# A change to a kernel

A Trainium2 kernel in raw Bass. Each change is traced through the code before it is run; then its result is given, and at the end why.

## The inputs

From the reference program:

~~~python
D_MODEL = 2048
BATCH = 1
SEQ = 128
DEPTH = 1
DEC_BATCH = 1
DEC_SEQ = 512
PAST_LEN = 256
GRID_W = 64
Q_BLOCK = 128
ROPE_THETA = 10000.0
EPS = 1e-6
H_A = 8
DK_A = 64
DV_A = 2 * DK_A
H_B = 8
KV_B = 2
DH_B = 128
G_B = H_B // KV_B
A_Q = H_A * 2 * DK_A
A_K = H_A * 2 * DK_A
A_V = H_A * DV_A
A_G = H_A * DV_A
B_Q = H_B * DH_B
B_K = KV_B * DH_B
B_V = KV_B * DH_B
B_G = H_B * DH_B
D_IN = A_Q + A_K + A_V + A_G + B_Q + B_K + B_V + B_G
D_MIX = A_V + B_Q
SPLIT_POINTS = [int(s) for s in np.cumsum([A_Q, A_K, A_V, A_G, B_Q, B_K, B_V])]
kernel_name = "hymba_diff_gqa_diffusion_step"
_drawn_inputs = setup_inputs
def setup_inputs(seed: int = 0) -> dict:
    key = jax.random.key(seed)
    ks = jax.random.split(key, 24)
    f = jnp.float32
    nrm = lambda k, s: jax.random.normal(k, s, f)
    d = D_MODEL
    return {
        "x_prompt": nrm(ks[0], (BATCH, SEQ, d)),
        "x_sample": nrm(ks[1], (DEC_BATCH, DEC_SEQ, d)),
        "cache_diff_k": nrm(ks[2], (DEC_BATCH, DEPTH, PAST_LEN, H_A, 2 * DK_A)),
        "cache_diff_v": nrm(ks[3], (DEC_BATCH, DEPTH, PAST_LEN, H_A, DV_A)),
        "cache_gqa_k": nrm(ks[4], (DEC_BATCH, DEPTH, PAST_LEN, KV_B, DH_B)),
        "cache_gqa_v": nrm(ks[5], (DEC_BATCH, DEPTH, PAST_LEN, KV_B, DH_B)),
        "c": nrm(ks[6], (DEC_BATCH, d)),
        "c_ctx": nrm(ks[7], (d,)),
        "w_ada": nrm(ks[8], (DEPTH, d, 3 * d)) * (0.5 * d ** -0.5),
        "b_ada": nrm(ks[9], (DEPTH, 3 * d)) * 0.02,
        "g_norm": 1.0 + 0.05 * nrm(ks[10], (DEPTH, d)),
        "w_in": nrm(ks[11], (DEPTH, d, D_IN)) * d ** -0.5,
        "lam_q1": nrm(ks[12], (DEPTH, H_A, DK_A)) * 0.1,
        "lam_k1": nrm(ks[13], (DEPTH, H_A, DK_A)) * 0.1,
        "lam_q2": nrm(ks[14], (DEPTH, H_A, DK_A)) * 0.1,
        "lam_k2": nrm(ks[15], (DEPTH, H_A, DK_A)) * 0.1,
        "subln_g": 1.0 + 0.05 * nrm(ks[16], (DEPTH, DV_A)),
        "q_norm_g": 1.0 + 0.05 * nrm(ks[17], (DEPTH, DH_B)),
        "k_norm_g": 1.0 + 0.05 * nrm(ks[18], (DEPTH, DH_B)),
        "w_out": nrm(ks[19], (DEPTH, D_MIX, d)) * D_MIX ** -0.5,
        "g_final": 1.0 + 0.05 * nrm(ks[20], (d,)),
    }
def setup_inputs(seed=0):
    import zlib
    import numpy as np
    out = dict(_drawn_inputs(seed))
    spreads = {}
    factors = {'cache_diff_k': 2.778,
     'cache_gqa_k': 8.0,
     'cache_gqa_v': 8.0,
     'lam_q1': 6.767,
     'lam_k1': 6.133,
     'lam_q2': 8.0,
     'lam_k2': 8.0,
     'subln_g': 8.0,
     'q_norm_g': 8.0}
    for name, (base, spread) in spreads.items():
        noise = np.random.default_rng([zlib.crc32(name.encode()), seed]).standard_normal(out[name].shape)
        drawn = base * np.exp(spread * noise) if base else spread * noise
        out[name] = __import__('jax').numpy.asarray(drawn.astype(out[name].dtype))
    for name, factor in factors.items():
        out[name] = (out[name] * factor).astype(out[name].dtype)
    return out
~~~

## The kernel

This version passes the check below. Parts that the changes do not touch are left out, as marked.

~~~python
import math
from contextlib import ExitStack
import numpy as np
import concourse.bass as bass
from concourse import mybir
F32 = mybir.dt.float32
F32R = mybir.dt.float32r
ALU = mybir.AluOpType
ACT = mybir.ActivationFunctionType
AX_X = mybir.AxisListType.X
P = 128
D_MODEL = 2048
KT = D_MODEL // P
TILES = 5
LAT = 4
PAST = 2
NKEY = (LAT + PAST) * P
H_A, DK_A = 8, 64
H_B, KV_B, DH = 8, 2, 128
# ... lines 20 to 22 left out
GRID_W = 64
# ... lines 24 to 28 left out
G_IT = 1
D_IT = G_IT + H_B // 2
OUT_IT = D_IT + H_A
# ... lines 32 to 58 left out
SEG_OF = [g for g, (it, k0, k1) in enumerate(SEGMENTS) for s in range(k0, k1)]
# ... lines 60 to 77 left out
STEPS = {
    1: [("O", -1)], 3: [("QK", 0)], 4: [("S", 0)], 5: [("S", 1)], 6: [("T", 0)], 7: [("S", 2), ("V", 0)],
    8: [("T", 1)], 9: [("S", 3), ("V", 1)], 10: [("T", 2)], 11: [("S", 4), ("V", 2)], 12: [("T", 3)],
    13: [("V", 3)], 14: [("T", 4)], 15: [("V", 4)],
}
STEPS_D = {s: work for s, work in STEPS.items() if s != 3}
STEPS_D[2] = [("QK", 0)]
LAST_STEPS = dict(STEPS_D)
LAST_STEPS[10] = [("T", 2), ("S", 4)]
LAST_STEPS[11] = [("V", 2), ("T", 3)]
LAST_STEPS[12] = [("V", 3), ("T", 4)]
# ... lines 89 to 92 left out
def group_kind(a):
    return "KV" if a == KV_IT else "G" if a < D_IT else "D"
def heads(a):
    return 2 if group_kind(a) == "G" else 1
def steps_at(it, s):
# ... lines 98 to 100 left out
    if it == KV_IT + 1:
        return [("QK", KV_IT, 0)] if s == KV_QK_STEP else []
    for kind, t in (LAST_STEPS if it == OUT_IT else STEPS_D if group_kind(it - 1) == "D" else STEPS).get(s, []):
        a = it - 1
        if kind == "O":
            a, t = a + t, 0
        if not 0 <= a < OUT_IT or (group_kind(a) == "KV" and kind != "QK"):
            continue
        if kind == "O" and group_kind(a) == "G":
            continue
        out.append((kind, a, t))
        if kind == "V" and group_kind(a) == "G":
            out.append(("GT", a, t))
    return out
def banks_of(kind, a, t):
    g = group_kind(a)
    if kind == "QK":
        return 4 if g == "KV" else 3
    if kind == "S":
        return (3 if g == "D" else 4) if t else 2
    if kind == "T":
        return (2 if t else 1) * (2 if g == "G" and t else 1)
    if kind == "O":
        return 2
    return 1
def parts_of(kind, a, t):
    if kind == "S" and group_kind(a) == "D":
        return 1
    return banks_of(kind, a, t)
def v_first(steps):
    return [kind for kind, *_ in steps][:2] == ["V", "T"]
def pieces_at(it, s):
    flat = [(*step, part) for step in steps_at(it, s) for part in range(parts_of(*step))]
    out = [[] for _ in range(TILES)]
    if it == OUT_IT and s in LAST_PLACES:
        for piece, place in zip(flat, LAST_PLACES[s]):
            out[place].append(piece)
        return out
    for i, piece in enumerate(flat):
        if len(flat) > TILES:
            out[i * TILES // len(flat)].append(piece)
        elif piece[0] in ("V", "GT"):
            out[TILES - 1 if s < KT - 1 else 1 + i].append(piece)
        else:
            out[i].append(piece)
    return out
def gate_unit(cc, k):
    return (cc - 1) * (KT // 4) + k // 4
GATE_PLACES = {1: [(1, s) for s in GATE_LATE], 2: [(1, 12), (1, 13)] + [(2, s) for s in GATE_LATE[:6]],
# ... lines 150 to 156 stand in the diff
    GATE_SUMS[(_it, _s)] = (0, [_k])
    if _k + 1 < KT:
        GATE_LOADS[divmod(KT * _it + _s + 1, KT)] = [(0, _k + 1)]
GATE_LOADS[(G_IT + 1, 1)] = [(0, 0)]
GATE_SUM_AT[(D_IT + 1, 0)] = GATE_ROWS_AT[(D_IT + 1, 0)] = GATE_OUT_AT[(D_IT + 1, 3)] = 0
for _cc in range(1, OUTS):
    _it = OUT_IT + _cc
    for _i, (_p, _s) in enumerate(GATE_PLACES[_cc]):
        GATE_SUMS[(OUT_IT + _p, _s)] = (_cc, [2 * _i, 2 * _i + 1])
    for _q, (_p, _s) in enumerate(GATE_LOAD_AT[_cc]):
        GATE_LOADS.setdefault((OUT_IT + _p, _s), []).append((_cc, _q))
    GATE_SUM_AT[(_it, GATE_OUT[_cc])] = GATE_ROWS_AT[(_it, GATE_OUT[_cc])] = GATE_OUT_AT[(_it, GATE_OUT[_cc] + 1)] = _cc
ADA_SLOTS = {2: [20, 22, 25, 29, 32, 35], 3: [38 + 4 * e for e in range(8)], 4: [70 + 3 * e for e in range(8)]}
OPEN_ADA = {5: [(1, 0)], 9: [(1, 1)], 11: [(1, 2)], 15: [(2, 0)], 18: [(2, 1)]}
OPEN_HT_ADA = {2: (1, 3)}
OPEN_COLS = 13
ADA_PIECES, MOD_AT = {}, {}
for _c, _slots in ADA_SLOTS.items():
    for _e, _i in enumerate(_slots):
        ADA_PIECES.setdefault(_i, []).append(("ADA", _c, _e + ADA_LOADS[_c] - len(_slots)))
    ADA_PIECES.setdefault(_slots[-1] + (1 if _c == 2 else 2), []).append(("COLS", _c, 0))
    MOD_AT[_slots[-1] // TILES] = _c
H_AT, _q = {}, 0
for _k in range(ADA_FIRST[2], KT):
    _c = max(c for c in range(BLOCKS) if ADA_FIRST[c] <= _k)
    _q = max([_q + 1] + [q for q, c in MOD_AT.items() if c == _c])
    H_AT[_q] = _k
def count_turns():
    first, place, used = {}, [], [0] * (RING + TILES)
    def take(key, banks):
        first[key] = len(place)
        for b in banks:
            place.append((b, used[b]))
            used[b] += 1
    take("VEC", [2])
    def block(c):
        take(("ADA", c), [c % 2])
        take(("COLS", c), [c % 2])
    for i in range(len(FIRST_TILES) * HT_GROUPS):
        take(("HT", i), [RING + i % TILES])
    for i, (g, t) in enumerate((g, t) for g in range(HT_GROUPS) for t in LATER_TILES):
        take(("HT", HT_GROUPS * t + g), [(RING + 3, RING + 4, 2)[i % 3]])
    for c in range(BLOCKS):
        block(c)
    b = 0
    for it in range(ITS):
        for s in range(KT):
            if (it, s) in GATE_SUM_AT:
                take(("GATE", GATE_SUM_AT[(it, s)]), [0])
            for step in steps_at(it, s):
                if step[0] == "QK":
                    b = 0
                n = banks_of(*step)
                if step[:2] == ("QK", KV_IT):
# ... lines 211 to 215 left out
TURN, PLACE = count_turns()
HT_USES = [sum(PLACE[TURN[("HT", i)]][0] == RING + t for i in range(TILES * HT_GROUPS)) for t in range(TILES)]
def build(nc, x_prompt, x_sample, cache_diff_k, cache_diff_v, cache_gqa_k, cache_gqa_v, c, c_ctx, w_ada,
# ... lines 219 to 235 left out
    at = [(nc.sbuf_base + 31) // 32 * 32]
# ... lines 237 to 261 left out
    q_hi, q_lo, k_hi, k_lo, v_hl = ([] for _ in range(5))
    for i in range(2):
        attn = (("q_hi", q_hi, [P, TILES * P]), ("q_lo", q_lo, [P, TILES * P]), ("k_hi", k_hi, [P, NKEY + P]),
# ... lines 265 to 275 left out
    lam_raw = [place(f"lam_raw{i}", [P, 2, H_A * DK_A], F32, start)[0] for i, start in enumerate((r1, pt0))]
# ... lines 277 to 299 left out
    gate_acc1, e0 = place("gate_acc1", [P, 2, NCOL], F32, e0)
    assert e0 <= e
    rs0 = region(4 * 2 * TILES * P)
    row_st, _ = place("row_st", [P, 2, TILES * P], F32, rs0)
    gate_b, _ = place("gate_b", [P, 2, NCOL], F32, rs0)
    rope_a = new("rope_a", [P, 2, LAT, DK_A // 2])
    rope_b = new("rope_b", [P, 2, LAT, DH // 2])
    ident = new("ident", [P, P])
    gate_sel = new("gate_sel", [P, 2, 2])
    norms = new("norms", [P, 3, DH])
    ada_rows = new("ada_rows", [P, 512])
    vec = new("vec", [P, 96])
    cs = new("cs", [P, 32])
    mod_a = new("mod_a", [P, KT, 2])
    mod_b = new("mod_b", [P, KT, 2])
    lam = new("lam", [P, 4, H_A])
    small = new("small", [P, 6, TILES, 2])
    stat = new("stat", [P, 2, 16])
    half = new("half", [P, 16])
    ssq = new("ssq", [P, TILES, 4])
    nmax, den, rden, fac, ms, rstd = (small[:, i] for i in range(6))
    mod_sum = small[:, :, :, :].rearrange("p a t c -> p (a t c)")
    with ExitStack() as ctx:
        z_ps = ctx.enter_context(nc.psum_tensor("z_ps", [P, TILES, NCOL], F32))
        ring = [ctx.enter_context(nc.psum_tensor(f"ring{b}", [P, 512], F32)) for b in range(RING)]
        banks = ring + [z_ps[:, t, :] for t in range(TILES)]
        def sem(name):
            return ctx.enter_context(nc.semaphore(name))
        x_in = [sem(f"x_in{t}") for t in range(TILES)]
        vec_in, lam_in, rope_in, norm_in = sem("vec_in"), sem("lam_in"), sem("rope_in"), sem("norm_in")
        ada_in = [sem(f"ada_in{b}") for b in range(ADA_RING)]
        raw_in = [sem(f"raw_in{b}") for b in range(RAW_RING)]
        raw_first = [sem(f"raw_first{b}") for b in range(RAW_RING)]
        ada_used = sem("ada_used")
        id_set = sem("id_set")
        ring_set = sem("ring_set")
        cs_step, cs_ready, mod_ready = sem("cs_step"), sem("cs_ready"), sem("mod_ready")
        x_sq, x_rstd, x_hat = sem("x_sq"), sem("x_rstd"), sem("x_hat")
        h_mod, h_hi, h_lo = sem("h_mod"), sem("h_hi"), sem("h_lo")
        w_hi_done, w_lo_done = sem("w_hi_done"), sem("w_lo_done")
        tile_done, z_full, z_free = sem("tile_done"), sem("z_full"), sem("z_free")
        bank_full = [sem(f"bank_full{b}") for b in range(RING + TILES)]
        bank_free = [sem(f"bank_free{b}") for b in range(RING + TILES)]
        act_chain, dve_chain, pool_chain = sem("act_chain"), sem("dve_chain"), sem("pool_chain")
        kv_in = sem("kv_in")
        qk_ready = sem("qk_ready")
        qk_hi_done = sem("qk_hi_done")
        q_twice = sem("q_twice")
        v_hi_done, v_lo_done = sem("v_hi_done"), sem("v_lo_done")
        sq_ready, zr_ready, zn_ready = sem("sq_ready"), sem("zr_ready"), sem("zn_ready")
        g_exp, g_one, g_inv, g_ready = sem("g_exp"), sem("g_one"), sem("g_inv"), sem("g_ready")
        max_ready, exp_done, p_ready = sem("max_ready"), sem("exp_done"), sem("p_ready")
        pt_hi_done = sem("pt_hi_done")
        o_part, o_sq, o_rstd, og_ready = sem("o_part"), sem("o_sq"), sem("o_rstd"), sem("og_ready")
        gr_ready = sem("gr_ready")
        row_out, row_in = ([sem(f"row_{w}{b}") for b in range(2)] for w in ("out", "in"))
        o_hi_done, o_lo_done = sem("o_hi_done"), sem("o_lo_done")
        state_out = sem("state_out")
        lam_ready = sem("lam_ready")
        gate0_in, gate_in = sem("gate0_in"), [sem(f"gate_in{b}") for b in range(2)]
        gate_summed, gate_bias, gate_out = sem("gate_summed"), sem("gate_bias"), sem("gate_out")
        sel_set = sem("sel_set")
        gate_b_in, x_add_in, gf_in = sem("gate_b_in"), sem("x_add_in"), sem("gf_in")
        y_add, y_sq, y_weighted, y_rstd = sem("y_add"), sem("y_sq"), sem("y_weighted"), sem("y_rstd")
        y_left, y_right, y_out = sem("y_left"), sem("y_right"), sem("y_out")
        def wait_full(eng, n):
            b, i = PLACE[n]
            eng.wait_ge(bank_full[b], i + 1)
        def wait_free(eng, n):
            b, i = PLACE[n]
            eng.wait_ge(bank_free[b], i + 1)
        def RB(n):
            return banks[PLACE[n][0]]
        def free_sem(n):
            return bank_free[PLACE[n][0]]
        def wait_tile(eng, q):
            g = SEG_OF[q]
            if seg_end(q):
                eng.wait_ge(z_full, TILES * (g + 1))
            else:
                eng.wait_ge(tile_done, q + 1 - g)
        def in_tokens(q):
            return len(ORDER) - W_LAST <= q < len(ORDER) - W_RING
        def w_of(q):
            if in_tokens(q):
                return [x[:, q % W_RING, 0:NCOL] for x in (xt_hi, xt_lo)]
            return [w[:, q % W_RING, :] for w in (w_hi, w_lo)]
        def part_of(it):
            return zs if it == KV_IT else part_g
        def linker(eng, s):
            n = [0]
            def link(ins):
                n[0] += 1
                ins.then_inc(s, 1)
                eng.wait_ge(s, n[0])
# ... lines 395 to 400 left out
        def qk_parts(a):
            n = TURN[("QK", a, 0)]
            g = group_kind(a)
            S, C = LAT * P, PAST * P
            if g == "D":
                return [(n, 0, S, q_hi[0][:, 0:S], q_lo[0][:, 0:S], True),
                        (n + 1, 0, S, k_hi[0][:, 0:S], k_lo[0][:, 0:S], True),
                        (n + 2, 0, C + P, k_hi[0][:, S:S + C + P], k_lo[0][:, S:S + C + P], False),
                        (n + 2, C + P, P, q_hi[0][:, S:S + P], q_lo[0][:, S:S + P], True)]
# ... lines 410 to 412 left out
            return [(n + c, 0, S, q_hi[c][:, 0:S], q_lo[c][:, 0:S], True) for c in range(2)] + \
                [(n + 2, P * c, P, q_hi[c][:, S:S + P], q_lo[c][:, S:S + P], c == 1) for c in range(2)]
        LOW, HIGH = slice(0, DK_A), slice(DK_A, P)
        HALVES = (LOW, HIGH)
        def qk_halves(a):
            n = TURN[("QK", a, 0)]
# ... lines 419 to 421 left out
        def t_parts(a, t):
            n = TURN[("T", a, t)]
# ... lines 424 to 429 left out
        for it_ in range(ITS):
            for s_ in range(KT):
                for kind_, a_, t_ in steps_at(it_, s_):
                    if kind_ == "T":
# ... lines 434 to 447 left out
        STATE_DONE = [32 * (1 + max(0, a - D_IT + 1)) for a in range(OUT_IT)]
        KV_LOADED = [32 * (1 + max(0, a - D_IT + 1)) for a in range(OUT_IT)]
# ... lines 450 to 452 left out
        def zs_free(eng, it):
# ... lines 454 to 457 left out
            wait_free(eng, TURN[("QK", it - 1, 0)] + banks_of("QK", it - 1, 0) - 1)
# ... lines 459 to 471 left out
        def load_w(eng, j):
# ... lines 473 to 477 left out
            if D_IT <= it < OUT_IT:
                for u in range(2):
                    eng.dma_start(dst[:, u, :].rearrange("p (s c) -> p s c", s=4),
                                  wa_v[it - D_IT, :, s + u]).then_inc(landed, 16)
# ... lines 482 to 485 left out
            elif it < D_IT:
                for u, c0 in enumerate((QB0, GB0)):
# ... lines 488 to 504 left out
        def _(sp):
# ... lines 506 to 527 left out
            for j, t in enumerate(LATER_TILES):
# ... lines 529 to 547 left out
        def _(pe):
# ... lines 549 to 631 left out
            def step_qk(a, part):
                n = TURN[("QK", a, 0)] + part
                g = group_kind(a)
                if part == 0:
                    pe.wait_ge(qk_ready, a + 1)
                    if g != "G":
                        pe.wait_ge(kv_in, KV_LOADED[a])
                bank = claim(n)
                if part < 2:
                    for t in range(1, TILES):
                        ins = transpose(bank, P * (t - 1), zs[:, t, DH * part:DH * (part + 1)])
                elif g == "G":
                    for c_ in range(2):
                        ins = transpose(bank, P * c_, zs[:, 0, DH * c_:DH * (c_ + 1)])
                else:
                    c_ = part - 2 if g == "KV" else 0
                    for j in range(PAST):
                        transpose(bank, P * j, kv_raw[:, 0, j, DH * c_:DH * (c_ + 1)])
                    if g == "KV":
                        ins = transpose(bank, P * PAST, zs[:, 0, DH * c_:DH * (c_ + 1)])
                    else:
                        transpose(bank, P * PAST, zs[:, 0, DH:2 * DH])
                        ins = transpose(bank, P * PAST + P, zs[:, 0, 0:DH])
                filled(ins, n)
            def s_pair(n, t):
                q0 = P * (t - 1) if t else LAT * P
                def score(out, c_, k0, kn, turn=None, start=True):
                    keys = k_hi[c_][:, k0:k0 + kn]
                    pe.matmul(out, q_hi[c_][:, q0:q0 + P], keys, start=start, stop=False, skip_group_check=True)
                    ins = pe.matmul(out, q_lo[c_][:, q0:q0 + P], keys, start=False, stop=True, skip_group_check=True)
                    if turn is not None:
                        filled(ins, turn)
                if t == 0:
                    for c_ in range(2):
                        score(claim(n + c_)[:, 0:P], c_, NKEY, P, n + c_)
                    return
                score(claim(n)[:, 0:512], 0, 0, 512, n)
                rest = claim(n + 2)
                score(rest[:, 0:256], 0, 512, NKEY - 512)
                score(claim(n + 1)[:, 0:512], 1, 0, 512, n + 1)
                score(rest[:, 256:512], 1, 512, NKEY - 512, n + 2, start=False)
            def step_s(a, t, part):
                n = TURN[("S", a, t)] + part
                if t == 0 and part == 0:
                    for u in range(3):
                        wait_free(pe, TURN[("QK", a, 0)] + u)
                if group_kind(a) == "D":
                    if t == 0:
                        pe.wait_ge(q_twice, 2 * (a - D_IT + 2))
                    s_pair(TURN[("S", a, t)], t)
                    return
                if t == 0:
                    c_, k0, kn, q0 = part, NKEY, P, LAT * P
                else:
                    (c_, u), q0 = divmod(part, 2), P * (t - 1)
                    k0, kn = ((0, 512), (512, NKEY - 512))[u]
                kh = (a - G_IT) // 2
                filled(split_matmul(claim(n)[:, 0:kn], q_hi[c_][:, q0:q0 + P], q_lo[c_][:, q0:q0 + P],
                                    k_hi[kh][:, k0:k0 + kn], k_lo[kh][:, k0:k0 + kn]), n)
            def step_t(a, t, part):
                if part == 0:
                    pe.wait_ge(p_ready, n_step(a, t) + 1)
                turn = TURN[("T", a, t)] + part
                bank = claim(turn)
                for n, c_, j0, m, col, _ in t_parts(a, t):
                    for j in range(m if n == turn else 0):
                        ins = transpose(bank, col + P * j, s_sb[:, t % 2, c_, P * (j0 + j):P * (j0 + j + 1)])
                filled(ins, turn)
            def step_v(a, t):
                n = TURN[("V", a, t)]
                pe.wait_ge(v_lo_done, V_DONE[a])
                for m, *_ in t_parts(a, t):
                    wait_free(pe, m)
                bank = claim(n)
                tiles = [(0, 0)] if t == 0 else [(j, j + 1) for j in range(LAT + PAST)]
                vh = 0 if group_kind(a) == "D" else (a - G_IT) // 2
                for j, vt in tiles:
                    keys = slice(P * j, P * (j + 1))
                    last = j == tiles[-1][0]
                    if group_kind(a) == "D":
                        ins = pe.matmul(bank[:, 0:DH], pt_f[:, keys], v_f[:, vt, :],
                                        start=(j == 0), stop=last)
                        continue
                    out = bank[:, :].rearrange("p (c u q) -> p c u q", c=2, u=2)
                    pe.matmul(bank[:, :].rearrange("p (c q) -> p c q", c=4), v_hl[vh][:, vt, 0:DH],
                              pt[:, :, :, keys].rearrange("p c u q -> p (c u) q"),
                              start=(j == 0), stop=False, skip_group_check=True)
                    ins = pe.matmul(out[:, :, 0, :], v_hl[vh][:, vt, DH:], pt[:, :, 0, keys],
                                    start=False, stop=last, skip_group_check=True)
                filled(ins, n)
            def step_gt(a, t):
                n = TURN[("GT", a, t)]
                pe.wait_ge(gr_ready, n_step(a, t) + 1)
                bank = claim(n)
                for c_ in range(2):
                    ins = transpose(bank, P * c_, sg[:, t, DH * c_:DH * (c_ + 1)])
                filled(ins, n)
            def step_o(a, part):
# ... lines 730 to 733 left out
                for i, t in enumerate(range(1, TILES) if part % 2 == 0 else [0]):
# ... lines 735 to 786 left out
            for q, (it, s) in list(enumerate(ORDER[:-W_LAST]))[OPEN:]:
                pieces = pieces_at(it, s)
                def between(t):
                    input_pieces(q, t)
                    for kind, a, tile, part in pieces[t]:
                        if kind == "QK":
# ... lines 793 to 795 left out
                        elif kind == "T":
# ... lines 797 to 814 left out
        def _(act):
# ... lines 816 to 899 left out
            def qk_his(a):
                if group_kind(a) == "D":
                    for of, n, col, w, at_col in qk_halves(a):
                        wait_full(act, n)
                        for c_, rows in enumerate(HALVES):
                            dst = (q_hi if of == "q" else k_hi)[c_]
                            copy(dst[rows, at_col:at_col + w], RB(n)[rows, col:col + w]).then_inc(qk_hi_done, 1)
                    return
                for n, col, w, hi, _, _ in qk_parts(a):
                    wait_full(act, n)
                    copy(hi, RB(n)[:, col:col + w]).then_inc(qk_hi_done, 1)
# ... lines 911 to 1042 left out
            for q, (it, s) in list(enumerate(ORDER))[OPEN:]:
# ... lines 1044 to 1062 left out
                for kind, a, t in late:
                    if kind == "T":
# ... lines 1065 to 1070 left out
                for kind, a, t in late:
                    if kind == "QK":
# ... lines 1073 to 1111 left out
        def _(dve):
# ... lines 1113 to 1119 left out
            def modulation_columns(c_):
# ... lines 1121 to 1123 left out
                if kts == 2:
                    rows = RB(n)[:, :].rearrange("p (i j q) -> p i q j", i=4, j=4)
                    ins = dve.tensor_reduce(mod_sum[:, 0:8].rearrange("p (i r) -> p i r", i=4), rows[:, :, 0:2, :], AX_X, ALU.add)
                else:
                    rows = RB(n)[:, :].rearrange("p (i k u q) -> p u i q k", i=4, k=2, u=2)
                    for u in range(2):
                        ins = dve.tensor_reduce(mod_sum[:, 8 * u:8 * u + 8].rearrange("p (i r) -> p i r", i=4), rows[:, u, :, 0:2, :],
# ... lines 1131 to 1206 left out
                                      ALU.add).then_inc(sq_ready, 1)
            def rotate(a):
                g = group_kind(a)
                if g != "D":
                    z2 = zs[:, :, 0:2 * DH].rearrange("p t (c d) -> p t c d", c=2)
                    if g == "KV":
                        dve.wait_ge(zr_ready, a + 1)
                        rs = stat[:, 1, 0:10].rearrange("p (t c) -> p t c", c=2)
                        link(dve.tensor_tensor(z2, z2, rs.unsqueeze(3).broadcast_to([P, TILES, 2, DH]), ALU.mult))
                    w = norms[:, 2 if g == "KV" else 1, :]
                    dve.tensor_tensor(z2, z2, w.unsqueeze(1).unsqueeze(1).broadcast_to([P, TILES, 2, DH]),
                                      ALU.mult).then_inc(zn_ready, 1)
                    dve.wait_ge(zn_ready, a + 1)
                ng, half_d, tab = (4, DK_A // 2, rope_a) if g == "D" else (2, DH // 2, rope_b)
                zz = zs[:, 1:, 0:2 * DH].rearrange("p t (g u d) -> p t g u d", g=ng, u=2)
                x1, x2 = zz[:, :, :, 0, :], zz[:, :, :, 1, :]
                cos, sin = (tab[:, u].unsqueeze(2).broadcast_to([P, LAT, ng, half_d]) for u in range(2))
                tmp = [(rope_k if g == "KV" else rope_t)[:, u, :].rearrange("p (t g d) -> p t g d", t=LAT, g=ng) for u in range(4)]
                dve.wait_ge(rope_in, 32)
                dve.tensor_tensor(tmp[0], x1, cos, ALU.mult)
                dve.tensor_tensor(tmp[1], x2, sin, ALU.mult)
                dve.tensor_tensor(tmp[2], x1, sin, ALU.mult)
                link(dve.tensor_tensor(tmp[3], x2, cos, ALU.mult))
                link(dve.tensor_tensor(x1, tmp[0], tmp[1], ALU.subtract))
                dve.tensor_tensor(x2, tmp[2], tmp[3], ALU.add).then_inc(qk_ready, 1)
            def v_lo(a):
                g = group_kind(a)
                if g != "KV":
                    return
                done = V_DONE[a] - 2 * N_VH[a]
                for c_ in range(N_VH[a]):
                    v0 = (2 * DH if g == "D" else 2 * DH + DH * c_)
                    dve.wait_ge(v_hi_done, done + c_ + 1)
                    dve.tensor_tensor(v_hl[c_][:, 0:TILES, DH:], zs[:, :, v0:v0 + DH],
                                      v_hl[c_][:, 0:TILES, 0:DH].bitcast(F32), ALU.subtract).then_inc(v_lo_done, 1)
                for c_ in range(N_VH[a]):
                    dve.wait_ge(v_hi_done, done + N_VH[a] + c_ + 1)
                    dve.tensor_tensor(v_hl[c_][:, TILES:, DH:], kv_raw[:, 1, :, DH * c_:DH * (c_ + 1)],
                                      v_hl[c_][:, TILES:, 0:DH].bitcast(F32), ALU.subtract).then_inc(v_lo_done, 1)
            def gate_inverse(a, t):
                w = DH * heads(a)
                dve.wait_ge(g_one, attn_groups_before(a) + 1)
                dve.reciprocal(sg[:, t, 0:w], sg[:, t, 0:w]).then_inc(g_inv, 1)
            def qk_los(a):
# ... lines 1251 to 1260 stand in the diff
                        for c_, rows in enumerate(HALVES):
                            hi = (q_hi if of == "q" else k_hi)[c_]
                            out = q_lo[c_][rows, cols] if of == "q" else hi[HALVES[1 - c_], cols]
                            ins = dve.tensor_tensor(out, RB(n)[rows, col:col + w], hi[rows, cols].bitcast(F32), ALU.subtract)
                        if i != 2:
                            ins.then_inc(free_sem(n), 1)
                    for c_, rows in enumerate(HALVES):
                        dve.tensor_copy(q_hi[c_][HALVES[1 - c_], :], q_hi[c_][rows, :].bitcast(F32)).then_inc(q_twice, 1)
                    return
                turns = [part[0] for part in qk_parts(a)]
                for n, col, w, hi, lo, last in qk_parts(a):
                    dve.wait_ge(qk_hi_done, q0 + max(i for i, m in enumerate(turns) if m == n) + 1)
                    ins = dve.tensor_tensor(lo, RB(n)[:, col:col + w], hi.bitcast(F32), ALU.subtract)
                    if last:
                        ins.then_inc(free_sem(n), 1)
            def score_max(a, t):
                m = n_step(a, t)
                n = TURN[("S", a, t)]
                for u in range(banks_of("S", a, t)):
                    wait_free(dve, n + u)
                dve.tensor_reduce(nmax[:, t, :], s_sb[:, t % 2, :, 0:(NKEY if t else P)], AX_X, ALU.max,
                                  negate=True).then_inc(max_ready, 1)
            def combine(a, t):
                m = n_step(a, t)
                b = t
                dve.wait_ge(exp_done, 2 * m + 2)
                ins = dve.reciprocal(rden[:, b, :], den[:, b, :])
                if group_kind(a) == "G":
                    ins.then_inc(p_ready, 1)
                    return
                link(ins)
                link(dve.tensor_scalar(fac[:, b, 0:1], rden[:, b, 1:2], den[:, b, 0:1], lam[:, 1, a - D_IT:a - D_IT + 1], ALU.mult,
                                       ALU.mult))
                kn = NKEY if t else P
                e1, e2 = s_sb[:, t % 2, 0, 0:kn], s_sb[:, t % 2, 1, 0:kn]
                dve.scalar_tensor_tensor(e1, e2, fac[:, b, 0:1], e1, ALU.mult, ALU.add).then_inc(p_ready, 1)
            def pt_los(a, t):
                if group_kind(a) == "D":
                    return
                turns = [part[0] for part in t_parts(a, t)]
                for n, c_, j0, w, col, last in t_parts(a, t):
                    dve.wait_ge(pt_hi_done, PT_BEFORE[(a, t)] + max(i for i, m in enumerate(turns) if m == n) + 1)
                    keys = slice(P * j0, P * (j0 + w))
                    ins = dve.tensor_tensor(pt_lo[c_][:, keys], RB(n)[:, col:col + P * w],
# ... lines 1305 to 1334 left out
            def gated(a, t):
# ... lines 1336 to 1341 left out
                dve.wait_ge(o_rstd, m - n_step(D_IT, 0) + 1)
                dve.scalar_tensor_tensor(og[:, t, 0:DH], o_sum[:, t % 2, 0:DH], rstd[:, t, 1:2], sg[:, t, 0:DH], ALU.mult,
                                         ALU.mult).then_inc(og_ready, 1)
            def rows_lo(a):
                n = TURN[("O", a, 0)]
                for c_ in range(heads(a)):
                    r = before(ROW_DONE, a) + c_
                    if r >= N_SPILL:
                        for u, tok in enumerate((slice(P, None), slice(0, P))):
# ... lines 1351 to 1360 left out
            def gate_rows_out(cc):
# ... lines 1362 to 1365 left out
                for j in range(4):
                    rows = slice(32 * j, 32 * j + 2)
                    ins = dve.tensor_tensor(ada_rows[rows, cols], RB(n)[rows, 0:P], ada_rows[rows, cols], ALU.add)
# ... lines 1369 to 1417 left out
            split_first(0)
            split_w(1)
            split_first(1)
            split_w(2)
            x_scale(3)
            split_w(3)
            x_scale(4)
            for t in LATER_TILES:
                h_copy(dve.tensor_copy, dve, t, 1)
            split_later(0)
            split_later(1)
            for t in LATER_TILES:
                h_copy(dve.tensor_copy, dve, t, 3)
            modulation_rows(1)
            modulation_columns(1)
            split_w(OPEN)
            split_w(OPEN + 1)
            split_h(2)
            split_w(OPEN + 2)
            split_h(3)
            late = []
            for q, (it, s) in list(enumerate(ORDER))[OPEN:]:
                c_step = chore_step(it, s)
                kg = q + W_AHEAD
                if seg_start(q) and SEG_OF[q] - 1 in ADDED + LAST_ADDED:
                    z_add(SEG_OF[q] - 1, TILES - 1)
                if it > OUT_IT and s == 0:
                    cc = it - OUT_IT - 1
                    dve.wait_ge(gate_b_in, 32 * (cc + 1))
                    dve.wait_ge(x_add_in, 32 * (cc + 1))
                    for t in range(TILES):
                        gated_y(cc, t)
                    for t in range(TILES):
                        add_x(cc, t)
                if kg < ITS * KT:
                    split_w(kg)
                if it > OUT_IT and s == TILES + 1:
                    weight_y(it - OUT_IT - 1)
                if q in MOD_AT:
                    modulation_rows(MOD_AT[q])
                    modulation_columns(MOD_AT[q])
                if q in H_AT:
                    split_h(H_AT[q])
                if it == 0 and s == KT - 1:
# ... lines 1462 to 1467 stand in the diff
                for kind, a, t in late:
                    if kind == "T":
                        pt_los(a, t)
                        gate_scale(a, t)
                for kind, a, t in old:
                    if kind == "S":
                        combine(a, t)
                first = s == 0 or it == OUT_IT and s == KT - 2
                if first:
                    for kind, a, t in old:
                        if kind == "V":
                            gated(a, t)
                if 0 < it <= OUT_IT:
                    if c_step == 0:
                        norm_sums(it - 1)
                        if group_kind(it - 1) == "KV":
                            norm_reduce(it - 1)
                        else:
                            rotate(it - 1)
                    if c_step == 1 and group_kind(it - 1) == "KV":
                        rotate(it - 1)
                    elif c_step == 1:
                        norm_reduce(it - 1)
                    if c_step == 2:
                        v_lo(it - 1)
                    if 4 <= s < 4 + TILES and group_kind(it - 1) != "KV":
                        gate_inverse(it - 1, s - 4)
                for kind, a, t in late:
                    if kind == "QK":
                        qk_los(a)
                    elif kind == "S":
                        score_max(a, t)
                    elif kind == "V" and not v_first(late):
                        o_high(a, t)
                    elif kind == "GT":
                        gated_turned(a, t)
                    elif kind == "O":
                        rows_lo(a)
                if not first:
                    for kind, a, t in old:
                        if kind == "V":
                            gated(a, t)
                if (it, s) in GATE_SUMS:
                    gate_sums(*GATE_SUMS[(it, s)])
# ... lines 1512 to 1534 left out
        def _(pool):
# ... lines 1536 to 1547 left out
            for j in range(2, EARLY_PAIRS):
                load_w(pool, j)
                if j == 5:
                    for i, v_ in enumerate((subln_g, q_norm_g, k_norm_g)):
# ... lines 1552 to 1554 left out
            def load_lambda():
                wait_full(pool, TURN[("ADA", BLOCKS - 1)])
                for i, (q_, k_) in enumerate(((lam_q1, lam_k1), (lam_q2, lam_k2))):
                    for u, v_ in enumerate((q_, k_)):
                        pool.dma_start(lam_raw[i][:, u, :], v_.rearrange("a h d -> a (h d)").broadcast_to([P, H_A * DK_A])
                                       ).then_inc(lam_in, 16)
            def load_kv(a):
# ... lines 1562 to 1564 left out
                if a:
                    prev = KV_IT if a == D_IT else a - 1
                    pool.wait_ge(v_lo_done, V_DONE[prev])
                    n = TURN[("QK", prev, 0)]
                    for u in range(banks_of("QK", prev, 0)):
# ... lines 1570 to 1575 left out
                for u, src in enumerate((dk_v, dv_v) if g == "D" else (gk_v, gv_v)):
                    if g == "D":
                        pool.dma_start(kv_raw[:, u, :, 0:DH], src[:, :, a - D_IT, :]).then_inc(kv_in, 16)
                    else:
                        pool.dma_start(kv_raw[:, u].rearrange("p j (h d) -> p j h d", h=2), src).then_inc(kv_in, 16)
            def state(it):
                g = group_kind(it)
                if g == "D":
                    pool.wait_ge(z_free, z_turn(it, 0))
                    pool.dma_start(new_dk[0, 0, :, it - D_IT, :], zs[:, 0, DH:2 * DH]).then_inc(state_out, 16)
                    pool.dma_start(new_dv[0, 0, :, it - D_IT, :], zs[:, 0, 2 * DH:3 * DH]).then_inc(state_out, 16)
# ... lines 1587 to 1602 left out
            def o_root(a, t):
                if group_kind(a) != "D":
                    return
                pool.wait_ge(o_sq, TILES * (a - D_IT) + t + 1)
# ... lines 1607 to 1628 left out
            def load_out_operands(cc):
                if cc:
                    pool.wait_ge(y_add, TILES * cc)
                else:
# ... lines 1633 to 1635 left out
                    wait_free(pool, TURN[("QK", OUT_IT - 1, 0)] + 2)
# ... lines 1637 to 1642 left out
                    pool.wait_ge(y_add, TILES * cc)
                for r in range(2):
                    pool.dma_start(gate_b[:, r, :], gate_rows[r:r + 1, NCOL * cc:NCOL * (cc + 1)].broadcast_to([P, NCOL])
                                   ).then_inc(gate_b_in, 16)
            def load_gate(cc, q):
                c0 = 2 * D_MODEL + NCOL * cc
                if cc == 0:
                    if q:
                        pool.wait_ge(gate_summed, q)
                    else:
                        for r in range(2):
                            pool.memset(gate_sel[:, r, r:r + 1], 1.0).then_inc(sel_set, 1)
                            pool.memset(gate_sel[:, r, 1 - r:2 - r], 0.0).then_inc(sel_set, 1)
                        pool.wait_ge(z_free, z_turn(G_IT, TILES - 1))
                    pool.dma_start(gate_raw0[:, :], ada_p[:, q, c0:c0 + NCOL]).then_inc(gate0_in, 16)
                    return
                if (cc, q) == (1, 0):
                    for u in range(2):
                        wait_full(pool, TURN[("O", OUT_IT - 1, 0)] + u)
                pool.wait_ge(gate_summed, KT + 4 * max(gate_unit(cc, 4 * q) - 1, 0))
                pool.dma_start(gate_raw1[:, gate_unit(cc, 4 * q) % 2, :, :], ada_p[:, 4 * q:4 * (q + 1), c0:c0 + NCOL]
                               ).then_inc(gate_in[gate_unit(cc, 4 * q) % 2], 16)
            load_kv(0)
            late = []
            for it, s in ORDER:
                c_step = chore_step(it, s)
                if 0 < it <= OUT_IT:
                    if c_step == 0 and group_kind(it - 1) == "D":
                        state(it - 1)
                    if c_step == 0 and it <= D_IT:
                        m = it - 1
                        pool.wait_ge(sq_ready, m + 1)
                        if m == KV_IT:
                            inv_root(stat[:, 1, 0:10], stat[:, 0, 0:10], 10, DH).then_inc(zr_ready, 1)
                        else:
                            link(pool.tensor_scalar(stat[:, 1, 0:10], stat[:, 0, 0:10], DH * EPS, None, ALU.add))
                            pool.tensor_tensor(stat[:, 1, 0:10], stat[:, 1, 0:10], half[:, 0:10],
                                               ALU.pow).then_inc(zr_ready, 1)
                    if c_step == 2 and it - 1 == KV_IT:
                        state(it - 1)
                    if s == 1 and group_kind(it - 1) != "KV":
                        gate_one(it - 1)
                    if 4 <= s < 4 + TILES and group_kind(it - 1) != "KV":
                        gate_mul(it - 1, s - 4)
                    if s == 5 and D_IT <= it < OUT_IT:
                        load_kv(it)
                if it == OUT_IT - 1 and s >= ROW_LAG - 1:
                    load_row(s - (ROW_LAG - 1))
                if (it, c_step) == (G_IT, 1):
                    load_lambda()
                if (it, c_step) == (G_IT, 4):
                    pool.wait_ge(qk_ready, G_IT)
                    bias = b_ada[:, 2 * D_MODEL:].rearrange("a (c j n) -> a c j n", c=OUTS, j=4)
                    for j in range(4):
                        for r in range(2):
                            pool.dma_start(ada_rows[32 * j + r:32 * j + r + 1, :].rearrange("p (c n) -> p c n", c=OUTS),
                                           bias[:, :, j, :]).then_inc(gate_bias, 16)
                if (it, s) in GATE_LOADS:
                    for cc, q in GATE_LOADS[(it, s)]:
                        load_gate(cc, q)
                if (it, s) in GATE_OUT_AT:
                    cc = GATE_OUT_AT[(it, s)]
                    wait_free(pool, TURN[("GATE", cc)])
                    for j in range(4):
                        c0 = NCOL * cc + P * j
                        pool.dma_start(gate_rows[:, c0:c0 + P], ada_rows[32 * j:32 * j + 2, P * cc:P * (cc + 1)]
                                       ).then_inc(gate_out, 16)
                for kind, a, t in late:
                    if kind == "V":
                        o_root(a, t)
                if s == 1 and it >= 2 and group_kind(it - 2) == "G":
                    spill_turned(it - 2)
                late = steps_at(it, s)
                for kind, a, t in late:
                    if kind == "O":
                        spill(a)
                    if kind == "V" and t == TILES - 1:
                        o_root(a, t)
                late = [step for step in late if step[0] != "V" or step[2] < TILES - 1]
                if it == OUT_IT and s == 10:
                    load_out_operands(0)
                    load_gate_rows(0)
                if it == OUT_IT and s == 15:
                    for u in range(2):
                        wait_free(pool, TURN[("O", OUT_IT - 1, 0)] + u)
                    pool.dma_start(gf_b[:, :], g_final.rearrange("(a d) -> a d", a=1).broadcast_to([P, D_MODEL])
                                   ).then_inc(gf_in, 16)
                if it > OUT_IT and s == 1:
                    load_out_operands(it - OUT_IT)
                if it > OUT_IT and s == GATE_OUT[it - OUT_IT] + 2:
                    load_gate_rows(it - OUT_IT)
            pool.wait_ge(y_sq, TILES * (OUTS - 1))
            for cc in range(1, OUTS - 1):
                link(pool.tensor_tensor(ssq[:, :, 0], ssq[:, :, 0], ssq[:, :, cc], ALU.add))
            link(pool.tensor_scalar(ssq[:, :, 0], ssq[:, :, 0], EPS, None, ALU.add))
            for t in range(TILES):
# ... lines 1739 to 1756 left out
def rope_table(rot_dim):
# ... lines 1758 to 1761 left out
    rows = (token // GRID_W).astype(np.float32)[:, None] * inv_freq
    cols = (token % GRID_W).astype(np.float32)[:, None] * inv_freq
    ang = np.concatenate([rows, cols], axis=-1)
    tab = np.stack([np.cos(ang), np.sin(ang)]).astype(np.float32).reshape(2, LAT, P, rot_dim // 2)
    return np.ascontiguousarray(tab.transpose(2, 0, 1, 3))
def kernel(**inputs):
# ... lines 1768 to 1777 left out
    for i, shape in enumerate(_OUTS):
# ... lines 1779 to 1782 left out
~~~

## The check

Each version is built for the chip and then run in the instruction-level simulator with its race detector on. The run must end, and the outputs must be finite and agree with the reference within bounds. A version can fail by a data race, a semaphore race, a deadlock, NaN or inf, wrong values, a read of memory that it has not written, or a refusal by the build. The simulator fills memory that was never written with NaN and refuses most reads of bytes that still belong to an earlier tile. The race detector takes semaphore waits and drains, with what follows from them, as order. Queue order serves between TensorE's matmuls and transposes, except in the row-tile case below; on another engine it does not order a compute instruction's write after an earlier compute instruction's read, whatever the distance. It also counts as data races, when nothing orders them, two engines on one PSUM bank and 32-partition quadrant, reads included; two matmuls from different row tiles of one tiling mode into one bank and quadrant; and two Pool instructions in which different Q7 cores both read or both write the same 16 partitions, the cores being counted from each operand's start partition. A wait on an engine's compute instruction covers its earlier compute instructions. Most reads of SBUF or PSUM bytes last written under another tensor's name are refused, padding included.

## Change 1, to the kernel above

~~~diff
--- before.py
+++ after.py
@@ -150,7 +150,7 @@
                3: [(2, 10), (2, 11), (2, 12), (2, 13)] + [(3, s) for s in GATE_LATE[:4]]}
 GATE_LOAD_AT = {1: [(1, 0), (1, 0), (1, 3), (1, 5)], 2: [(1, 8), (1, 10), (1, 14), (2, 3)],
                 3: [(2, 5), (2, 8), (2, 12), (2, 14)]}
-GATE_OUT = {1: 11, 2: 9, 3: 6}
+GATE_OUT = {1: 10, 2: 9, 3: 6}
 GATE_SUMS, GATE_SUM_AT, GATE_ROWS_AT, GATE_OUT_AT, GATE_LOADS = {}, {}, {}, {}, {}
 for _k in range(KT):
     _it, _s = G_IT + 1 + _k // len(GATE_EARLY), GATE_EARLY[_k % len(GATE_EARLY)]
@@ -1251,10 +1251,6 @@
                 q0 = sum(QKP[:a])
                 if group_kind(a) == "D":
                     halves = qk_halves(a)
-                    if a == D_IT:
-                        dve.wait_ge(qk_hi_done, q0 + 1)
-                        for c_, rows in enumerate(HALVES):
-                            dve.memset(q_lo[c_][HALVES[1 - c_], :].bitcast(F32), 0.0).then_inc(q_twice, 1)
                     for i, (of, n, col, w, at_col) in enumerate(halves):
                         dve.wait_ge(qk_hi_done, q0 + (2 * i + 2 if n != halves[-1][1] else QKP[a]))
                         cols = slice(at_col, at_col + w)
@@ -1462,6 +1458,11 @@
                     weigh_norm()
                 if it == G_IT and s == KT - 2:
                     minus_lambda()
+                if (it, s) == (D_IT + 1, 1):
+                    for n in range(TURN[("T", D_IT - 1, TILES - 1)], TURN[("T", D_IT - 1, TILES - 1)] + 4):
+                        wait_full(dve, n)
+                    for c_, rows in enumerate(HALVES):
+                        dve.memset(q_lo[c_][HALVES[1 - c_], :].bitcast(F32), 0.0).then_inc(q_twice, 1)
                 old, late = late, steps_at(it, s)
                 if v_first(late):
                     o_high(*late[0][1:])
~~~

### Trace

1. The diff, hunk by hunk.
 - `GATE_OUT = {1: 11, ...}` becomes `{1: 10, ...}`. It moves `GATE_SUM_AT`, `GATE_ROWS_AT` from (OUT_IT+1, 11) to (OUT_IT+1, 10), `GATE_OUT_AT` from step 12 to 11, and `load_gate_rows(1)` from s == 13 to 12. It touches ring bank 0's turn for ("GATE", 1), `ada_rows`, `gate_rows` and `gate_b`.
 - `qk_los` loses, for a == D_IT, a wait on `qk_hi_done` and two memsets of the idle halves of `q_lo[0]`, `q_lo[1]`, each adding 1 to `q_twice`.
 - The DVE loop gains, at (D_IT+1, 1), four `wait_full` on the turns of ("T", D_IT-1, 4), then the same two memsets.

2. Constants: G_IT = 1, D_IT = 1 + 4 = 5, OUT_IT = 13, KV_IT = 0 by the order of kinds. The last G group is a = 4, processed during it = 5; its tail T and V steps come at it = 5, steps 14 and 15. The first D group is a = 5, processed in it = 6 = D_IT+1. `STEPS_D` applies there, since group_kind(5) is D: QK at step 2, S at 4 and on.

3. Does the memset come before the subtractions of group 5? The new block runs at (6, 1), ahead of the loop over `late`; `qk_los(5)` is called at (6, 2). The memset writes `q_lo[c_][HALVES[1-c_]]` and the subtraction writes `q_lo[c_][rows]`: for c=0 memset of partitions 64 to 127, subtraction in 0 to 63. The bytes are disjoint.

4. `q_twice` count. `step_s` at t = 0 waits for `2 * (a - D_IT + 2)`: 4 for a = 5, 6 for a = 6. The memsets give 2, the copies in group 5 give 2. The total is unchanged, and all increments are on DVE in the same order. At 4, memsets and copies are done.

5. Are the old readers of `q_lo` finished? The readers are the G group's `step_s(4, t)`, whose last is S of t = 4 at (5, 11), and its split matmuls precede T(4, 4) in the PE queue. `banks_of("T", 4, 4)` is 2 * 2 = 4, so the turns are n to n+3, matching the four waits. PE completes matmuls in program order by the Trainium skill's TensorE page, and a wait on an engine's compute instruction covers its earlier compute instructions. T(4, 4) is at (5, 14), after S(4, 4) at (5, 11), so the reads are ordered.

6. Could those waits hang? T(4, 4) sits in PE's queue at it = 5, step 14. It depends on `p_ready` from `combine(4, 4)`, placed on DVE in it = 5, and on the earlier bank frees. By DVE's (6, 1), `pt_los(4, 4)` has already waited on `pt_hi_done`, whose ACT copies need those banks full. So the semaphores are already at the value. Closed.

7. Earlier writers of `q_lo`: `qk_los(4)` on DVE at (5, 3). Write after write on the same engine: the S matmuls read those bytes after DVE's completion through `free_sem`, and T(4, 4) follows; the memset is ordered through step 5's wait.

8. Does anything else occupy the `q_lo` bytes, or does the buffer serve another name? The `place` lines at 265 to 275 and 277 to 299 are left out. In the old place, the memset waited `qk_hi_done` of group 5. Its new place is only one step earlier, and `q_lo` holds live G data until S(4, 4). The last DVE writing under another name would need to fall between (6, 1) and (6, 2); nothing printed does.

9. The wait removed, `qk_hi_done >= q0 + 1`: did it serve others? The loop following waits `q0 + 2 * i + 2` for each bank, a higher value on the same semaphore. Nothing is lost.

10. GATE_OUT[1]. Which sums feed it? `GATE_PLACES[1]` is `[(1, s) for s in GATE_LATE]`, sums at (14, s) over eight pairs. `GATE_PLACES[2]` starts with (1, 12), (1, 13), then `GATE_LATE[:6]` of it 15; `[3]` is (2, 10) to (2, 13) plus `GATE_LATE[:4]`. Each list must hold 8 for 16 k's, so GATE_LATE has 8 entries. With group 2 in iteration 2 taking the first 6 and ending before GATE_OUT 9, and group 3 the first 4 before 6, is the eighth entry at most 10, or 9?

11. Fitting: four entries before 6 suits 2, 3, 4, 5; six before 9 suits up to 7 or 8; the eighth would then be 9 or 10. If 10, the order inside a step matters. In DVE, `gate_sums` runs at the end of step s, while `gate_rows_out` is in lines 1512 to 1534, left out but after the sums.

12. On PE, the ("GATE", 1) matmul at (14, 10) would wait for `gate_summed` from sums in step 10, if any. `GATE_OUT` of 9 and 6 stand one to three steps after their last sums; if 2's six entries are 2 to 7, that gives 7 and 9, and if 3's four are 2 to 5, 5 and 6. For 1 the eighth is 9, then 10 is one step after. Contiguity is an inference, as GATE_LATE is unseen.

13. Pool: `GATE_LOADS` for cc = 2 at (14, 8), (14, 10), (14, 14) wait `gate_summed` of unit counts. The (2, 1) load at step 10 waits KT + 4 * (gate_unit(2, 4) - 1) = 16 + 4 * 4, all of column 1's sums if each counts one per k. It stands before `GATE_OUT_AT` at step 11, and those sums do not depend on it. `load_gate_rows(1)` at step 12 follows step 11's write; its `y_add` wait is 5 for cc = 1, met from DVE's (14, 0).

14. Bank 0's turn: `count_turns` recomputes from the same `GATE_SUM_AT`, so turns and order agree. At it 14 no attention steps compete.

15. The riskiest new access is the memset of `q_lo` at (6, 1), closed by `wait_full(dve, n)` on the turns of T(4, 4). The residual doubt is the unseen GATE_LATE. The forecast is a pass.

Verdict before the run: it passes the check (chance of passing: 77 in 100).

### Result

The version passed the check. It also gave the right result on a Trainium2 chip.

## Why change 1 passed

A near version failed with a data race:

~~~text
RaceCondition: Serialization hazard (Pool instruction with Q7 core 4 writing SBUF partitions 64-79 then Pool instruction with Q7 core 0 writing SBUF partitions 64-79): the earlier instruction is Pool instruction #124 and engine Pool is only synchronized with Pool instructions through #118 when the current instruction issues; two Q7 cores both reading, or both writing, the same 16 SBUF partitions at the same time can corrupt data and hang the Pool engine (seen on trn2 hardware). Make the Pool engine wait for the earlier instruction's completion before it issues the current one.
Earlier instruction:
[cut]
~~~

From that version to this one:

~~~diff
--- before.py
+++ after.py
@@ -345,5 +345,5 @@
         qk_ready = sem("qk_ready")
         qk_hi_done = sem("qk_hi_done")
-        q_twice, q_zero = sem("q_twice"), sem("q_zero")
+        q_twice = sem("q_twice")
         v_hi_done, v_lo_done = sem("v_hi_done"), sem("v_lo_done")
         sq_ready, zr_ready, zn_ready = sem("sq_ready"), sem("zr_ready"), sem("zn_ready")
@@ -678,6 +678,5 @@
                 if group_kind(a) == "D":
                     if t == 0:
-                        pe.wait_ge(q_zero, 2)
-                        pe.wait_ge(q_twice, 2 * (a - D_IT + 1))
+                        pe.wait_ge(q_twice, 2 * (a - D_IT + 2))
                     s_pair(TURN[("S", a, t)], t)
                     return
@@ -1460,4 +1459,9 @@
                 if it == G_IT and s == KT - 2:
                     minus_lambda()
+                if (it, s) == (D_IT + 1, 1):
+                    for n in range(TURN[("T", D_IT - 1, TILES - 1)], TURN[("T", D_IT - 1, TILES - 1)] + 4):
+                        wait_full(dve, n)
+                    for c_, rows in enumerate(HALVES):
+                        dve.memset(q_lo[c_][HALVES[1 - c_], :].bitcast(F32), 0.0).then_inc(q_twice, 1)
                 old, late = late, steps_at(it, s)
                 if v_first(late):
@@ -1686,8 +1690,4 @@
                 if it == OUT_IT - 1 and s >= ROW_LAG - 1:
                     load_row(s - (ROW_LAG - 1))
-                if (it, s) == (D_IT + 1, 2):
-                    wait_full(pool, TURN[("QK", D_IT, 0)])
-                    for c_, rows in enumerate(HALVES):
-                        pool.memset(q_lo[c_][HALVES[1 - c_], :].bitcast(F32), 0.0).then_inc(q_zero, 1)
                 if (it, c_step) == (G_IT, 1):
                     load_lambda()
~~~

The riskiest access is the zeroing of `q_lo` at `(D_IT + 1, 1)`, because the last G group's score matmuls read those bytes. `wait_full(dve, n)` on the four turns of T(4, 4) keeps it right: S(4, 4) is issued at (5, 11), T(4, 4) at (5, 14), and matmuls complete in program order by the Trainium skill's TensorE page. Group 5's scores wait for `q_twice` at 4: two memsets plus two copies, all on DVE.

The near version put the memsets on Pool. `q_lo[0][HALVES[1]]` starts at partition 64, so counted from the operand's start, core 0 writes 64 to 79. An earlier Pool instruction, #124, had core 4 on 64 to 79, so its operand started at partition 0. Pool was synchronized only through #118, and `wait_full(pool, TURN[("QK", D_IT, 0)])` waits for PE, not for #124. The message does not name #124; `gate_one(5)` at (6, 1) is a likely candidate.

The deciding rule, two Q7 cores on the same 16 partitions unordered, is the message's and the check's. It concerns partitions, not bytes. The Trainium skill's GPSIMD page agrees that consecutive Pool instructions are no barrier between cores. `dve.memset` on VectorE has no Q7 cores, so the hazard is absent here.

The trace in hindsight. The forecast was right. Step 5 decided it, with steps 4 and 7: reads of `q_lo` are finished before the memset, and the count of 4 is met. No step that decides the forecast is proved false. Step 9 is inexact: the entries on the last bank wait for `q0 + QKP[a]`, not `q0 + 2 * i + 2`, and `QKP` is left out. Steps 6 (the ACT copies), 8, 10 to 12 and part of 13 lean on left-out lines, `GATE_LATE` above all. Step 14's "At it 14 no attention steps compete" is unsupported: the printed `1: [("O", -1)]` would give O(12) at (14, 1) unless the left-out start of `steps_at` returns first. The pass settles the doubt over `GATE_OUT` at 10 and over other names on `q_lo`'s bytes, for these runs.

To carry over. When a memset of part of the partitions moves between engines or earlier in time, check which wait ends the last reader of its bytes; on Pool, also check earlier Pool instructions on the same partitions with another start partition, even on other bytes.
